# A change to a kernel

A Trainium2 kernel in raw Bass. Each change is traced through the code before it is run; then its result is given, and at the end why.

## The inputs

From the reference program:

~~~python
D_MODEL = 1024
BATCH = 1
SEQ = 256
DEPTH = 2
CHUNK = 64
N_A_LAYERS = DEPTH // 2
N_B_LAYERS = DEPTH - N_A_LAYERS
MIX_WIDTH = D_MODEL
MEM_TOKENS = 256
MEM_HEADS = 4
MEM_WIDTH = D_MODEL // 4
MEM_HEAD_DIM = MEM_WIDTH // MEM_HEADS
A_WIDTH = MIX_WIDTH - MEM_WIDTH
A_HEADS = 4
A_HEAD_DIM = A_WIDTH // A_HEADS
A_CONV = 4
B_HEAD_DIM = 64
B_HEADS = A_WIDTH // B_HEAD_DIM
B_WIDTH = B_HEADS * B_HEAD_DIM
BAND_CHUNKS = 9
BAND = BAND_CHUNKS * CHUNK
KV_PAD = BAND - CHUNK
MAX_REL = 128
REL_SIZE = MAX_REL + CHUNK
D_FF = ((8 * D_MODEL // 3 + 127) // 128) * 128
FFN_CONV = 3
A_IN = 4 * A_WIDTH + 2 * A_HEADS + MEM_WIDTH
B_IN = B_WIDTH + MEM_WIDTH
EPS = 1e-6
GRID_W = 64
CTX_LEN = 256
NA_HEADS = 8
NA_HEAD_DIM = 64
NA_WIDTH = NA_HEADS * NA_HEAD_DIM
NA_KH = 8
NA_KW = 16
HG_HEADS = 4
HG_KEY_DIM = 128
HG_VAL_DIM = 128
HG_KEY = HG_HEADS * HG_KEY_DIM
HG_VAL = HG_HEADS * HG_VAL_DIM
HG_CHUNK = 32
D_FF_2 = 2816
CONV_W = 3
N_EVEN = (DEPTH + 1) // 2
N_ODD = DEPTH // 2
def setup_inputs(seed=0):
    out = dict(first_inputs(seed))
    for name, value in second_inputs(seed + 1).items():
        if name != "x":
            out[name + "_2"] = value
    return out
def setup_inputs(seed=0):
    import zlib
    import numpy as np
    out = dict(_drawn_inputs(seed))
    spreads = {}
    factors = {'a_conv_b': 6.293,
     'ffn_conv_b': 3.687,
     'norm_mix_w_2': 4.556,
     'norm_ffn_w_2': 5.873,
     'na_rpb_2': 8.0,
     'hg_lb_logits_2': 8.0,
     'hg_norm_w_2': 8.0,
     'od_conv_b_2': 64.0,
     'ffn_conv_b_2': 8.0,
     'final_norm_w_2': 8.228}
    for name, (base, spread) in spreads.items():
        noise = np.random.default_rng([zlib.crc32(name.encode()), seed]).standard_normal(out[name].shape)
        drawn = base * np.exp(spread * noise) if base else spread * noise
        out[name] = __import__('jax').numpy.asarray(drawn.astype(out[name].dtype))
    for name, factor in factors.items():
        out[name] = (out[name] * factor).astype(out[name].dtype)
    return out
~~~

## The kernel

This version passes the check below. Parts that the changes do not touch are left out, as marked.

~~~python
import concourse.bass as bass
from concourse import mybir
from contextlib import ExitStack
FP = mybir.dt.float32
FR = mybir.dt.float32r
U32 = mybir.dt.uint32
ACT = mybir.ActivationFunctionType
ALU = mybir.AluOpType
AXX = mybir.AxisListType.X
P = 128
D = 1024
KB = D // P
T = 256
EPS = 1e-6
FF = 2816
NI = FF // 256
RING = 3
NEG = -1e30
MH, MD = 4, 192
BH = 12
HGH = 4
CH = 32
# ... lines 23 to 26 left out
def beside(order, prefix):
    out = []
    for n, name in enumerate(order):
        if name == "ada":
            out.append((f"{prefix}{order[:n].count(name)}", 1, "ada", None))
        elif name not in order[:n]:
            kind = "tm" if name[:-1] in ("kv_v", "a_v") else "fm"
            out.append((name, 1, kind, "lat2" if name.startswith("b_q") else "lat"))
    return out
STREAM = [
    ("mk0", 1, "fm", "ctx"), ("mv0", 1, "tm", "ctx"), ("mk1", 1, "fm", "ctx"), ("mv1", 1, "tm", "ctx"),
    ("a_qm", 1, "fm", "lat"), *beside(A_BESIDE, None), ("a_qk", 4, "fm", "lat"), ("a_o", 3, "fm", "lat"),
# ... lines 39 to 47 stand in the diff
class Job:
    def __init__(self, unit, kind, half, src, number, banked):
        self.unit, self.kind, self.half, self.src = unit, kind, half, src
        self.number, self.banked = number, banked
def plan():
    jobs, unit, number, banked, last, ada, seen, split = {}, 0, 0, 0, [], {}, 0, [0]
    for name, units, kind, src in STREAM:
# ... lines 55 to 66 left out
        jobs[name] = out
# ... lines 68 to 71 left out
        return ("g", "u")[u]
    return ("g", "u", "down")[(u - 2) % 3] if u < 3 * NI - 1 else "down"
# ... lines 74 to 79 stand in the diff
        if name == "ada":
            out[n] = ("ada", f"{prefix}{order[:n].count(name)}")
        else:
            out[n] = (order[:n].count(name), JOBS[name][0])
# ... lines 84 to 87 left out
for _n, _w in [("mix_g", 16), ("ffn_g", 16), ("kv_g", 8), ("fin_g", 8), ("mix_w2", 16), ("ffn_w2", 16),
               ("fin_w2", 8), ("a_conv", 60), ("a_head", 6), ("ffn_conv", 4 * NI * 8), ("od_conv", 32),
               ("ada_b", 96), ("hg_lb", 16), ("hg_w", 4), ("cc", 16), ("gate_b", 8)]:
    VECS[_n] = (_at, _w)
    _at += _w
# ... lines 93 to 99 stand in the diff
HCONS = {"m_f": (0, T), "m_b": (T, T), "scan_f": (512, 512), "scan_b": (1024, 512)}
def build(nc, io, out):
    JN = JOBS
    with ExitStack() as ctx:
        def sb(name, shape, dt=FP):
            return ctx.enter_context(nc.sbuf_tensor(name, shape, dt))
        def sem(name):
            return ctx.enter_context(nc.semaphore(name))
# ... lines 108 to 120 left out
        ones = sb("ones", [P, P])
        gw = sb("gw", [P, KB, 8])
        lb = sb("lb", [P, 4, 2, HGH])
        rs = sb("rs", [P, T])
        var = sb("var", [P, T])
# ... lines 126 to 130 left out
        def area(at, *shape):
            n = 1
            for s in shape:
                n *= s
            assert at + n <= arena_floats, (at, n)
            a = arena[:, at:at + n]
            if len(shape) == 1:
                return a
            if len(shape) == 2:
                return a.rearrange("p (a b) -> p a b", b=shape[1])
            return a.rearrange("p (a b c) -> p a b c", b=shape[1], c=shape[2])
# ... lines 142 to 147 left out
        s_am = [idle(1536, T), idle(1792, T)]
# ... lines 149 to 181 left out
        hf = [area(0, HGH, 512), area(2048, HGH, 512)]
        hv = area(4096, 4, 512)
        hq = area(6144, HGH, T)
        hg = area(7168, HGH, T)
# ... lines 186 to 188 left out
        s_q = [area(11264 + T * i, T) for i in range(2)]
        s_k = [area(11776 + T * i, T) for i in range(2)]
# ... lines 191 to 200 stand in the diff
        ogc = area(2048, 2, T)
        ocu = area(2560, 2, T)
        ocv = area(3072, 2, T)
        def vc(name, c=0, n=1):
            at = VECS[name][0] + c
            return vec[:, at:at + n]
        def cn(name):
            if name in HCONS:
                return idle(*HCONS[name])
            at, w = CONS[name]
            return con[:, at:at + w]
        def psum(name):
            return ctx.enter_context(nc.psum_tensor(name, [P, 512], FP))
        L = [psum("L0"), psum("L1")]
        Dn = [psum(f"D{i}") for i in range(4)]
        M0 = psum("M0")
        N0 = psum("N0")
        ident = cn("ident")
# ... lines 219 to 221 left out
        def tile(h, qb, q, k, w, v, mix, bufs, bias=None, nb=0, needs=None):
            pr = (h % 2) * 64
            return dict(w=w, pr=pr, qb=qb, mix=mix + h // 2, bias=bias, nb=nb, v=v, p=bufs[0], needs=needs,
                        t=bufs[1], q=q[pr:pr + 64, h // 2, qb * P:qb * P + P], k=k(slice(pr, pr + 64), h // 2, w))
        def memory_tiles(layer, q, bufs, needs):
            return [tile(h, qb, q, lambda p, c, w: mkv[p, layer, 0, c * T:c * T + w], T,
                         [mkv[:, layer, 1, kb * 256 + h * 64:kb * 256 + h * 64 + 64] for kb in range(2)],
                         6, bufs, needs=needs) for h in range(4) for qb in range(2)]
        T_A = memory_tiles(0, qm, (a_p, a_t), "a_qm")
        T_B = memory_tiles(1, bqm, (b_p, b_t), "b_qm") + \
            [tile(h, qb, bq, lambda p, c, w: bk[p, c, 0:w], P * (qb + 1),
# ... lines 233 to 239 stand in the diff
        NARROW = ([Dn[0], Dn[1]], [Dn[2]], [N0[:, 0:T], Dn[3][:, 0:T]])
        WIDE = ([Dn[0], Dn[1], L[1]], [Dn[2], Dn[3]], [N0[:, 0:T], L[0][:, 0:T]])
        ld = {n: sem(f"ld_{n}") for n in ("x", "mem", "vec", "con", "gate", "ctx", "band", "nbias", "hcons")}
        raw_full = [sem(f"raw_full{i}") for i in range(RING)]
        raw_used = [sem(f"raw_used{i}") for i in range(RING)]
        unit_hi = sem("unit_hi")
        job_done, job_evac = sem("job_done"), sem("job_evac")
        out_done = sem("out_done")
        dve_step, act_step = sem("dve_step"), sem("act_step")
        R = {n: sem(n) for n in (
            "ones_set", "cc_ready", "rows_clear", "ada_out", "ada_turned", "ctx_hi", "ctx_lo", "sq_done", "ss_done", "rv_done", "rs_done", "t_done",
            "h_hi_done", "h_lo_done", "x_ready", "mod_ready", "q_silu", "o_sig",
            "gate_tm", "gate_sum", "gate_T", "gate_in", "gate_e", "gate_l", "row_ready", "em_exp", "em_ready",
            "acol_T", "acol_ready", "ml_s", "ml_arg", "ml_e", "ml_mask", "ml_p", "ml_num", "ml_sq", "ml_ss",
            "ml_post", "ml_rv", "ml_rs", "ml_h", "mix_hi_done", "mix_lo_done", "ffn_act", "hdh_done", "hdl_done", "down_done",
# ... lines 255 to 262 left out
        def evacuated(name):
            j = JOBS[name][0]
            return j.banked
        def stored(name):
            return JOBS[name][-1].banked + 1
# ... lines 268 to 273 left out
        def _(sp):
# ... lines 275 to 282 left out
            for v in range(whole * RING, NU):
                sp.wait_ge(*used(v - RING))
                sp.dma_start(raw[v % RING][:], io["units"][v]).then_inc(raw_full[v % RING], 16)
# ... lines 286 to 290 left out
        def _(gp):
            def windows(ap, pattern):
                return bass.AP(tensor=ap.tensor, offset=ap.offset, ap=pattern)
            nc.gpsimd.memset(ones[:], 1.0).then_inc(R["ones_set"], 1)
            gp.wait_ge(ld["con"], 16)
            for h in range(MH):
                gp.wait_ge(R["ml_e"], h + 1)
                for c in (0, T):
                    nc.gpsimd.tensor_tensor(m_e[:, c:c + P], m_e[:, c:c + P], cn("causal"), ALU.mult) \
                        .then_inc(R["ml_mask"], 1)
            gp.wait_ge(R["rs_done"], 3)
            for h in range(BH):
                for qb in range(2):
                    w = P * (qb + 1)
                    gp.dma_start(band[:, h, P * qb:P * qb + w],
                                 windows(io["relx"][h, P * (1 - qb):256], [[1, P], [1, w]])) \
                        .then_inc(ld["band"], 16)
            gp.wait_ge(R["hdl_done"], 2 * NI)
            gp.dma_start(ctxx, io["ctx"]).then_inc(ld["ctx"], 16)
# ... lines 310 to 328 stand in the diff
                act.wait_ge(*used(j.unit))
                if copied[0]:
                    act.wait_ge(R["ada_turned"], copied[0])
                A.activation(ada_row[:], m_rows, ACT.Copy).then_inc(R["ada_out"], 1)
                copied[0] += 1
            def upto(v):
                while made[0] <= min(v, NU - 1):
                    if made[0] not in ADA_UNITS:
                        hi(made[0])
                    made[0] += 1
            def jobs(name, after=None):
                for n, j in enumerate(JOBS[name]):
                    upto(j.unit + 2)
                    if after:
                        act.wait_ge(job_evac, j.banked + 1)
                        after(n, j)
# ... lines 345 to 347 left out
            def root():
                stats[0] += 1
                act.wait_ge(R["rv_done"], stats[0])
                A.activation(rs[:], var[:], ACT.Sqrt).then_inc(R["rs_done"], 1)
# ... lines 352 to 356 left out
            def apply(shift=None, col=0, before=None):
                base = KB * applied[0]
                applied[0] += 1
                if before:
                    act.wait_ge(job_done, before)
                for k in range(KB):
                    act.wait_ge(R["t_done"], base + k + 1)
                    dst = h_hi[:, k, col:col + T]
# ... lines 365 to 370 left out
            def attention(tl, t0, g0, banks, beside={}, after={}):
                n = len(tl)
                SB_, PT_, OB = banks
                for i in range(n + 5):
                    if i < n:
# ... lines 376 to 379 left out
                        A.activation(a["p"][g % 3][:, 0:a["w"]], SB_[g % len(SB_)][:, 0:a["w"]], ACT.Exp,
                                     bias=small[g % 3][:, 0:1], accum_out=small[g % 3][:, 1:2]) \
# ... lines 382 to 394 left out
                    kind, j = beside.get(i, (None, None))
# ... lines 396 to 399 left out
                    kind, j = beside.get(i - 2, (None, None))
# ... lines 401 to 460 left out
            def q_silu(n, j):
                dst = (aq if n < 3 else ak)[:, 2 * (n % 3):2 * (n % 3) + 2, :]
                A.activation(dst, m_y[n % 2], ACT.Silu).then_inc(R["q_silu"], 1)
            def o_sig(n, j):
                dst = ao[:, 2 * n:2 * n + 2, :]
# ... lines 466 to 476 left out
            for h in range(MH + 1):
# ... lines 478 to 482 left out
                if h:
# ... lines 484 to 487 left out
                    A.activation(m_sq[:, 0, :], Dn[2][:, 0:T], ACT.Square).then_inc(R["ml_sq"], 1)
# ... lines 489 to 494 left out
            A.activation(m_v, m_v, ACT.Sqrt).then_inc(R["ml_rs"], 1)
# ... lines 496 to 516 left out
            stat(ctxx, lambda i: (ld["ctx"], 16))
            act.wait_ge(R["mod_ready"], 1)
# ... lines 519 to 538 stand in the diff
                s = e % 2
                if e < 2 * HGH:
                    act.wait_ge(R["hg_fg"], e + 1)
                    A.activation(s_b[s], s_fg[s], ACT.Ln).then_inc(R["hg_g"], 1)
                if 0 < e <= 2 * HGH:
# ... lines 544 to 546 left out
                    A.activation(s_kt.rearrange("p a b -> p (a b)"), Dn[1][:], ACT.Copy).then_inc(R["hg_kdt"], 1)
                    rows_out()
                if e < 2 * HGH:
# ... lines 550 to 552 left out
                    A.activation(s_q[s], s_b[s][:, 0:T], ACT.Exp).then_inc(R["hg_e"], 1)
                    A.activation(s_k[s], s_b[s][:, 0:T], ACT.Exp, scale=-1.0).then_inc(R["hg_e"], 1)
                    ends = s_b[s][:, CH - 1:T:CH] if s == 0 else s_b[s][:, 0:T:CH]
                    A.activation(s_dec[s][:], ends, ACT.Exp).then_inc(R["hg_e"], 1)
                    act.wait_ge(R["hg_bd"], e + 1)
                    A.activation(s_bd[s], s_bd[s], ACT.Exp).then_inc(R["hg_e"], 1)
                if 0 < e <= 2 * HGH:
# ... lines 560 to 569 stand in the diff
                    A.activation(rs[:], var[:], ACT.Sqrt).then_inc(R["hg_rs"], 1)
                    act.wait_ge(R["hg_h"], h + 1)
# ... lines 572 to 578 stand in the diff
            root()
            apply(lambda k: mod[:, 0, 24 + k, 0:1])
# ... lines 581 to 585 left out
            def o_round(n, j):
                if n % 2:
                    act.wait_ge(R["od_h"], n // 2 + 1)
                    A.activation(mix_hi[:, n - 1:n + 1, :], ocv, ACT.Copy).then_inc(R["mix_hi_done"], 1)
# ... lines 590 to 596 left out
        def _(dve):
            V = nc.vector
            steps, made, stats, applied, rounded = [0], [0], [0], [0], [0]
            def step(ins):
                ins.then_inc(dve_step, 1)
                steps[0] = steps[0] + 1
            def sync():
                dve.wait_ge(dve_step, steps[0])
            def lo(v):
                dve.wait_ge(unit_hi, SPLIT[v] + 1)
                V.tensor_tensor(wlo[v % RING][:], raw[v % RING][:], whi[v % RING][:].bitcast(FP), ALU.subtract) \
                    .then_inc(raw_used[v % RING], 1)
            def upto(v):
                while made[0] <= min(v, NU - 1):
                    if made[0] not in ADA_UNITS:
                        lo(made[0])
                    made[0] += 1
            def bank(j):
                return L[j.banked % 2]
            def jobs(name, evac, after={}):
                for n, j in enumerate(JOBS[name]):
                    upto(j.unit + 2)
                    dve.wait_ge(job_done, j.number + 1)
                    evac(n, j, bank(j)).then_inc(job_evac, 1)
                    if n in after:
                        after[n]()
            def pair(ap):
                return ap.rearrange("p (a b) -> p a b", b=T)
# ... lines 625 to 630 left out
            def apply(g, src=None, dst=None, shift=None, col=0, before=None, to_h=True):
                src = x if src is None else src
                dst = t if dst is None else dst
# ... lines 634 to 665 left out
            def attention(tl, t0, g0, mixbase, banks, beside={}, evac=None, after={}):
                n = len(tl)
                SB_, PT_, OB = banks
                for i in range(n + 4):
# ... lines 670 to 687 left out
                    kind, j = beside.get(i - 1, (None, None))
# ... lines 689 to 695 left out
            def residual(name, gate=None):
                def evac(n, j, b):
                    if gate is None:
                        dst = x[:, 2 * n:2 * n + 2, :]
# ... lines 700 to 704 left out
            def ffn(name, f, offsets, gate=None):
# ... lines 706 to 712 left out
                def tap(i, n):
                    def col(c):
# ... lines 715 to 759 left out
                for n in range(4):
# ... lines 761 to 767 left out
                    else:
                        for c in range(2):
                            dst = x[:, 2 * n + c, :]
# ... lines 771 to 849 left out
            def numerator(h):
                full, half, pr = pieces(h)
# ... lines 852 to 884 left out
            for h in range(MH):
                full, half, pr = pieces(h)
# ... lines 887 to 911 left out
            def mask_band():
                dve.wait_ge(ld["band"], 16 * 2 * BH)
                V.memset(band[64:128, :, 64:128], NEG).then_inc(R["bias_ready"], 1)
                V.memset(band[64:128, :, P + 192:P + 256], NEG).then_inc(R["bias_ready"], 1)
# ... lines 916 to 927 left out
            def modulation(layer, gains):
                dve.wait_ge(R["ada_turned"], 24 * (layer + 1))
                bias = vc("ada_b", 48 * layer, 48).unsqueeze(2).to_broadcast([P, 48, 2])
# ... lines 931 to 943 left out
            stat()
            apply(lambda k: gain[:, 0, k:k + 1], src=ctxx, shift=lambda k: mod[:, 0, k, 1:2], col=T)
# ... lines 946 to 957 stand in the diff
            step(V.tensor_tensor(lb[:, 0], lg[:, 0], lb[:, 2], ALU.subtract))
            V.tensor_tensor(lb[:, 1], lg[:, 1], lb[:, 2], ALU.subtract).then_inc(R["lb_in"], 1)
# ... lines 960 to 966 left out
            step(V.tensor_scalar(lb[:, 3], lb[:, 2], -1.0, 1.0, ALU.mult, ALU.add))
            step(V.memset(s_am[0], 0.0))
# ... lines 969 to 985 stand in the diff
                dve.wait_ge(R["hg_att"], e + 1)
# ... lines 987 to 1005 left out
            def states(e):
# ... lines 1007 to 1012 left out
                for a, b in zip(chunks[:-1], chunks[1:]):
# ... lines 1014 to 1017 left out
                    else:
                        step(ins)
# ... lines 1020 to 1030 stand in the diff
                if i < passes:
                    forget(i)
# ... lines 1033 to 1045 stand in the diff
                    dve.wait_ge(R["mix_hi_done"], MIX["B"] + h + 1)
                    V.tensor_tensor(mix_lo[:, 4 + h, :], hf[0][:, h, T:512], mix_hi[:, 4 + h, :].bitcast(FP),
                                    ALU.subtract).then_inc(R["mix_lo_done"], 1)
# ... lines 1049 to 1072 stand in the diff
            apply(lambda k: gain[:, 2, k:k + 1], shift=lambda k: mod[:, 0, 24 + k, 0:1])
            ffn("ffn2", 2, CENTRED3, lambda k: mod[:, 0, 40 + k, 0:1])
# ... lines 1075 to 1081 left out
            def short_conv(n):
                dve.wait_ge(job_evac, JOBS["o_cu"][2 * n + 1].banked + 1)
                at = VECS["od_conv"][0] + 8 * n
                if n:
                    dve.wait_ge(R["mix_lo_done"], MIX["na"] + n)
# ... lines 1087 to 1090 left out
                dve.wait_ge(R["mix_hi_done"], MIX["na"] + n + 1)
                V.tensor_tensor(mix_lo[:, 2 * n:2 * n + 2, :], ocv, mix_hi[:, 2 * n:2 * n + 2, :].bitcast(FP),
                                ALU.subtract).then_inc(R["mix_lo_done"], 1)
            for n, j in enumerate(JOBS["o_cu"]):
                upto(j.unit + 2)
                dve.wait_ge(job_done, j.number + 1)
                c_or_u(n, j, bank(j)).then_inc(job_evac, 1)
                dve.wait_ge(job_evac, j.banked + 1)
# ... lines 1099 to 1107 left out
        def _(pe):
            mm = nc.tensor.matmul
# ... lines 1110 to 1114 left out
            def job(j, first=False, h_base=None, mixed=None, parts=(0, 1)):
                s = j.unit % RING
                w = [r[s][:].rearrange("p (k n) -> p k n", n=256) for r in (whi, wlo)]
                rows = (mix_hi, mix_lo) if j.src == "mix" else (h_hi, h_lo)
                c0, cw = {"lat": (0, T), "lat2": (T, T), "mix": (0, T), "ctx": (T, T), "both": (0, 512)}[j.src]
                if 0 in parts:
                    pe.wait_ge(*used(j.unit))
                    if j.banked >= 2:
                        pe.wait_ge(job_evac, j.banked - 1)
                b = L[j.banked % 2]
                for part in (0,) if j.kind == "fm2" else parts:
                    for k in range(KB):
                        if first and part == 0 and h_base is not None:
                            pe.wait_ge(R["h_lo_done"], h_base + k + 1)
                        if first and part == 0 and mixed is not None:
                            pe.wait_ge(R["mix_lo_done"], mixed(k))
                        if j.kind in ("fm", "ffn"):
                            dst = b[:, part * T:part * T + T]
                            W = [q[:, k, part * P:part * P + P] for q in w]
                            H = [q[:, k, c0:c0 + cw] for q in rows]
                        elif j.kind == "fm2":
                            dst = b[:]
                            W = [q[:, k, j.half * P:j.half * P + P] for q in w]
                            H = [q[:, k, :] for q in rows]
                        else:
                            dst = b[:, part * 256:part * 256 + 256]
                            at = (c0 if j.kind == "tm" else j.half * T) + part * P
                            W = [q[:, k, at:at + P] for q in rows]
                            H = [q[:, k, :] for q in w]
                        ins = mm3(dst, W, H, k == 0, k == KB - 1)
                if 1 in parts:
                    ins.then_inc(job_done, 1)
            def jobs(name, fresh=False, after={}, mixed=None):
                for n, j in enumerate(JOBS[name]):
                    job(j, n == 0, h_in[0] if fresh else None, mixed)
                    if n == 0 and fresh:
                        h_in[0] += KB
                    if n in after:
                        after[n]()
            def turn(n):
                pe.wait_ge(R["ada_out"], n + 1)
# ... lines 1156 to 1163 stand in the diff
                for i in range(2):
                    for g in range(4):
                        k = 2 * g + i
                        ins = mm(m_rows[32 * g:32 * g + 2, :], sc[:, k, :], raw[v % RING][:, k * 256:k * 256 + 256],
                                 start=i == 0, stop=i == 1)
                ins.then_inc(raw_used[v % RING], 1)
# ... lines 1170 to 1179 left out
            def residual(name, mixed):
                if name == "e_out":
                    pe.wait_ge(R["mix_lo_done"], MIX["na"])
                jobs(name, after={1: lambda: sums(0), 2: lambda: sums(1)}, mixed=mixed)
                sums(2)
                sums(3)
# ... lines 1186 to 1191 stand in the diff
                        if g >= len(SB_):
# ... lines 1193 to 1208 stand in the diff
                        after[i]()
                    if 0 <= i - 2 < n:
# ... lines 1211 to 1218 left out
                    if i >= 3:
# ... lines 1220 to 1225 left out
                        dst = OB[(g0 + gg) % 2][pr:pr + 64, c:c + P]
# ... lines 1227 to 1230 left out
            def ffn(name, f):
                jl = JOBS[name]
                j0, u0, b0 = jl[0].number, jl[0].unit, jl[0].banked
                def chunk(r, i, which):
                    s = (u0 + r) % RING
                    pe.wait_ge(raw_used[s], i + ((u0 + r) // RING + 1))
                    pe.wait_ge(job_evac, i * 2 + (b0 + which - 1))
# ... lines 1238 to 1314 left out
            def scores(h):
                full, half, pr = pieces(h)
# ... lines 1317 to 1336 left out
            for h in range(MH):
                full, half, pr = pieces(h)
# ... lines 1339 to 1345 left out
                weighted(Dn[2][hp, T:512], lambda s: av[:, s, half * P + pr:half * P + pr + 64])
                weighted(Dn[3][:, 0:T], lambda s: ones[:, 0:P]).then_inc(R["ml_num"], 1)
# ... lines 1348 to 1355 stand in the diff
            jobs("kv_k0", fresh=True)
            jobs("b_qm", fresh=True)
# ... lines 1358 to 1360 left out
            ffn("ffn1", 1)
            stat()
# ... lines 1363 to 1377 stand in the diff
                for tb in range(2):
                    mm(Dn[0][:, tb * P:tb * P + P], s_k[d][:, tb * P:tb * P + P], s_q[d][:, tb * P:tb * P + P],
                       start=True, stop=True)
# ... lines 1381 to 1419 stand in the diff
            jobs("o_b", fresh=True)
            jobs("o_cu")
            residual("o_out", lambda k: MIX["na"] + k // 2 + 1)
            ffn("ffn3", 3)
def kernel(**inputs):
# ... lines 1425 to 1433 left out
    def units(w):
        n = w.shape[1] // 256
        return w.reshape(KB, P, n, 256).transpose(2, 1, 0, 3).reshape(n, P, 2048)
# ... lines 1437 to 1444 left out
    ev = [units(e[:, 512 * i:512 * i + 512]) for i in range(8)]
    oc, ou = units(o[:, D:2 * D]), units(o[:, 2 * D:])
    mem_kv = [units(a["mem_w_kv"][l]) for l in range(2)]
    ada = [units(a["ada_w_2"][l]) for l in range(2)]
# ... lines 1449 to 1454 left out
    stream = [
        mem_kv[0], mem_kv[1],
        units(wa[:, 3080:]), units(wa[:, 1536:2304]), units(wa[:, :1536]), units(wa[:, 2304:3072]), ada[0][:8],
        units(a["a_w_out"][0]),
# ... lines 1459 to 1465 stand in the diff
    ]
    def taps(w, b, order):
        return np.concatenate([cols(w[list(order)]).transpose(0, 2, 1), cols(b)[:, :, None]], axis=2)
# ... lines 1469 to 1486 left out
    same = (q // CH) == (k // CH)
# ... lines 1488 to 1495 left out
    cc = np.arange(64)[None, :]
    consts = {
        "ident": np.eye(P, dtype=f32), "flip": np.eye(P, dtype=f32)[::-1], "causal": (q <= k).astype(f32),
# ... lines 1499 to 1510 stand in the diff
        "units": np.concatenate(stream), "hcons": hcons, "relx": relx, "nax": nax,
    }
    nc = bacc.Bacc("TRN2", target_bir_lowering=False, num_devices=1)
    io = {}
    for n in arrays:
        arrays[n] = np.ascontiguousarray(arrays[n])
        io[n] = nc.dram_tensor(f"in_{n}", arrays[n].shape, FP, kind="ExternalInput").ap()
# ... lines 1518 to 1522 left out
~~~

## The check

Each version is built for the chip and then run in the instruction-level simulator with its race detector on. The run must end, and the outputs must be finite and agree with the reference within bounds. A version can fail by a data race, a semaphore race, a deadlock, NaN or inf, wrong values, a read of memory that it has not written, or a refusal by the build. The simulator fills memory that was never written with NaN and refuses most reads of bytes that still belong to an earlier tile.

## Change 1, to the kernel above

~~~diff
--- before.py
+++ after.py
@@ -39,9 +39,14 @@
     ("ada_a", 8, "ada", None), ("a_out", 4, "fm", "mix"), ("ffn0", 3 * NI, "ffn", "lat"),
     ("kv_k0", 1, "fm", "lat"), ("b_qm", 1, "fm", "lat2"), *beside(B_BESIDE, "ada_b"),
     ("b_out", 4, "fm", "mix"), ("ffn1", 3 * NI, "ffn", "lat"),
-    ("e_ff", 2, "fm2", "both"), ("e_fb", 2, "fm2", "both"), ("e_hi", 2, "tm2", "both"),
-    ("e_hq", 2, "fm", "lat"), ("e_hg", 2, "fm", "lat"), ("ada_h", 24, "ada", None),
-    ("e_nq", 2, "fm", "lat"), ("e_nk", 2, "fm2", "both"), ("e_nv", 2, "tm2", "both"),
+    ("e_ff0", 1, "fm2", "both"), ("e_fb0", 1, "fm2", "both"), ("e_hi0", 1, "tm2", "both"), ("e_hq0", 1, "fm", "lat"),
+    ("e_ff1", 1, "fm2", "both"), ("ada_h0", 3, "ada", None),
+    ("e_hg0", 1, "fm", "lat"), ("e_hq1", 1, "fm", "lat"), ("ada_h1", 3, "ada", None),
+    ("e_fb1", 1, "fm2", "both"), ("ada_h2", 3, "ada", None),
+    ("e_hi1", 1, "tm2", "both"), ("ada_h3", 3, "ada", None),
+    ("e_hg1", 1, "fm", "lat"), ("e_nk0", 1, "fm2", "both"), ("ada_h4", 6, "ada", None),
+    ("e_nk1", 1, "fm2", "both"), ("ada_h5", 6, "ada", None),
+    ("e_nq", 2, "fm", "lat"), ("e_nv", 2, "tm2", "both"),
     ("e_out", 4, "fm", "mix"), ("ffn2", 3 * NI, "ffn", "lat"),
     ("o_b", 4, "fm", "lat"), ("o_cu", 8, "fm", "lat"), ("o_out", 4, "fm", "mix"), ("ffn3", 3 * NI, "ffn", "lat"),
 ]
@@ -74,6 +79,12 @@
 JOBS, NU, LAST, ADA, SPLIT = plan()
 MODS = [(n, j) for n in ADA for j in JOBS[n]]
 ADA_UNITS = {j.unit for _, j in MODS}
+def prior_job(v):
+    same = [u for u in range(v % RING, v, RING) if u not in ADA_UNITS]
+    return LAST[same[-1]] if same else 0
+H_BESIDE = [JOBS["e_ff1"], JOBS["e_hg0"] + JOBS["e_hq1"], JOBS["e_fb1"], JOBS["e_hi1"],
+            [JOBS["e_hg1"][0], JOBS["e_nk0"][0]], [JOBS["e_nk0"][1]], [JOBS["e_nk1"][0]], [JOBS["e_nk1"][1]]]
+H_ADA = ADA["ada_h0"]
 def pieces_beside(order, prefix):
     out = {}
     for n, name in enumerate(order):
@@ -93,7 +104,7 @@
 NVEC = _at
 CONS = {}
 _at = 0
-for _n, _w in [("ident", 128), ("flip", 128), ("causal", 128), ("row4", 4), ("fold", 2), ("na", 64)]:
+for _n, _w in [("ident", 128), ("flip", 128), ("causal", 128), ("row4", 4), ("fold", 2)]:
     CONS[_n] = (_at, _w)
     _at += _w
 NCON = _at
@@ -191,10 +202,10 @@
         s_kt = area(12288, 4, P)
         s_st = area(12800, NCH, P)
         s_vb = area(13824, 2, 512)
-        nbias = area(0, 48, 64)
-        nq = area(3072, 4, T)
-        nk = area(4096, 4, 512)
-        nv = area(6144, 4, 512)
+        nk = [hf[0][:, 0, :], hf[1][:, 0, :], hf[0][:, 1, :], hf[1][:, 1, :]]
+        nv = hv
+        nq = hq
+        nbias = area(10752, 48, 64)
         n_p = [area(8192 + 512 * i, 512) for i in range(3)]
         n_t = [area(9728 + 512 * i, 512) for i in range(2)]
         ogb = area(0, KB, T)
@@ -233,7 +244,7 @@
                   [bv[:, kb, h * 64:h * 64 + 64] for kb in range(qb + 1)], 0, (b_p, b_t),
                   band[:, h, P * qb:P * qb + P * (qb + 1)], P * (qb + 1), f"b_q{h // 4}")
              for h in range(BH) for qb in range(2)]
-        T_N = [tile(h, qb, nq, lambda p, c, w: nk[p, c, 0:w], 512,
+        T_N = [tile(h, qb, nq, lambda p, c, w: nk[c][p, 0:w], 512,
                     [nv[:, kb, h * 64:h * 64 + 64] for kb in range(4)], 0, (n_p, n_t),
                     nbias[:, h * 6 + 2 - 2 * qb:h * 6 + 6 - 2 * qb, :].rearrange("p a b -> p (a b)"), T)
                for h in range(8) for qb in range(2)]
@@ -310,19 +321,15 @@
             gp.wait_ge(R["h_lo_done"], KB * 7)
             gp.dma_start(t[:].rearrange("p k n -> p (k n)")[:, 0:1536], io["hcons"]).then_inc(ld["hcons"], 16)
             gp.wait_ge(R["mix_lo_done"], MIX["hg"])
-            for half in range(2):
-                for h in range(8):
-                    gp.dma_start(nbias[64 - 64 * half:128 - 64 * half, 6 * h:6 * h + 6, :],
-                                 windows(io["nax"][h, 1 - half, 0:64], [[1, 64], [127, 6], [1, 64]])) \
-                        .then_inc(ld["nbias"], 16)
+            gp.dma_start(nbias, io["nax"]).then_inc(ld["nbias"], 16)
         @block.scalar
         def _(act):
             A = nc.scalar
             made, stats, applied, copied = [0], [0], [0], [0]
             def hi(v):
                 act.wait_ge(raw_full[v % RING], 16 * (v // RING + 1))
-                if v >= RING:
-                    act.wait_ge(job_done, LAST[v - RING])
+                if prior_job(v):
+                    act.wait_ge(job_done, prior_job(v))
                 A.activation(whi[v % RING][:], raw[v % RING][:], ACT.Copy).then_inc(unit_hi, 1)
             def rows_out():
                 name, j = MODS[copied[0]]
@@ -519,20 +526,16 @@
             apply(lambda k: mod[:, 0, k, 1:2], T)
             stat(x, lambda i: (R["t_done"], KB * 5 + 2 * i + 2))
             apply(lambda k: mod[:, 0, k, 0:1])
-            def f_sig(d):
-                def run(n, j):
-                    A.activation(hf[d][:, n, :], hf[d][:, n, :], ACT.Sigmoid).then_inc(R["hgf_sig"], 1)
-                return run
-            def hq_silu(dst):
-                def run(n, j):
-                    A.activation(dst[:, 2 * n:2 * n + 2, :], dst[:, 2 * n:2 * n + 2, :], ACT.Silu) \
-                        .then_inc(R["hgq_silu"], 1)
-                return run
-            jobs("e_ff", f_sig(0))
-            jobs("e_fb", f_sig(1))
-            jobs("e_hi")
-            jobs("e_hq", hq_silu(hq))
-            jobs("e_hg", hq_silu(hg))
+            def f_sig(d, h):
+                A.activation(hf[d][:, h, :], hf[d][:, h, :], ACT.Sigmoid).then_inc(R["hgf_sig"], 1)
+            def silu(a):
+                A.activation(a, a, ACT.Silu).then_inc(R["hgq_silu"], 1)
+            def of(name, half=0):
+                act.wait_ge(job_evac, JOBS[name][half].banked + 1)
+            jobs("e_ff0", lambda n, j: f_sig(0, n if j.half == 0 else 1))
+            jobs("e_fb0", lambda n, j: f_sig(1, n if j.half == 0 else 1))
+            jobs("e_hi0")
+            jobs("e_hq0", lambda n, j: silu(hq[:, 0:2, :]))
             act.wait_ge(R["lb_in"], 1)
             A.activation(lb[:, 0:2], lb[:, 0:2], ACT.Exp).then_inc(R["lb_exp"], 1)
             for e in range(2 * HGH + 2):
@@ -560,10 +563,29 @@
                     rows_out()
                 if e == 2 * HGH:
                     upto(JOBS["e_nq"][0].unit + 1)
+                if e < 2 * HGH:
+                    upto(H_BESIDE[e][-1].unit)
+                if e == 2:
+                    for h in (2, 3):
+                        of("e_ff1", h - 2)
+                        f_sig(0, h)
+                if e == 3:
+                    of("e_hg0")
+                    silu(hg[:, 0:2, :])
+                    of("e_hq1")
+                    silu(hq[:, 2:4, :])
+                if e == 4:
+                    for h in (2, 3):
+                        of("e_fb1", h - 2)
+                        f_sig(1, h)
+                if e == 6:
+                    of("e_hg1")
+                    silu(hg[:, 2:4, :])
                 if e >= 2 and e % 2 == 0:
                     h = e // 2 - 1
                     act.wait_ge(R["hg_o"], e)
-                    A.activation(hf[0][:, h, 0:T], L[h % 2][:, 0:T], ACT.Square).then_inc(R["hg_sq"], 1)
+                    A.activation(hf[1][:, h, 0:T], N0[:, 0:T], ACT.Copy).then_inc(R["hg_sq"], 1)
+                    A.activation(hf[0][:, h, 0:T], N0[:, 0:T], ACT.Square).then_inc(R["hg_sq"], 1)
                 if e >= 3 and e % 2 == 1:
                     h = (e - 3) // 2
                     act.wait_ge(R["hg_rv"], h + 1)
@@ -572,7 +594,6 @@
                     A.activation(mix_hi[:, 4 + h, :], hf[0][:, h, T:512], ACT.Copy).then_inc(R["mix_hi_done"], 1)
             rows_out()
             jobs("e_nq")
-            jobs("e_nk")
             jobs("e_nv")
             attention(T_N, len(T_A) + len(T_B), 10, WIDE)
             jobs("e_out", lambda n, j: square(x, n))
@@ -946,12 +967,10 @@
             stat()
             dve.wait_ge(R["h_lo_done"], rounded[0])
             apply(lambda k: gain[:, 1, k:k + 1], shift=lambda k: mod[:, 0, k, 0:1])
-            for d, name in ((0, "e_ff"), (1, "e_fb")):
+            for d, name in ((0, "e_ff0"), (1, "e_fb0")):
                 jobs(name, lambda n, j, b, d=d: V.tensor_copy(hf[d][:, n, :], b[:]))
-            jobs("e_hi", lambda n, j, b: V.tensor_copy(hv[:, 2 * (n % 2):2 * (n % 2) + 2, 256 * (n // 2):256 * (n // 2) + 256],
-                                                       pair(b[:])))
-            jobs("e_hq", lambda n, j, b: V.tensor_copy(hq[:, 2 * n:2 * n + 2, :], pair(b[:])))
-            jobs("e_hg", lambda n, j, b: V.tensor_copy(hg[:, 2 * n:2 * n + 2, :], pair(b[:])))
+            jobs("e_hi0", lambda n, j, b: V.tensor_copy(hv[:, 2 * n:2 * n + 2, 0:256], pair(b[:])))
+            jobs("e_hq0", lambda n, j, b: V.tensor_copy(hq[:, 0:2, :], pair(b[:])))
             lg = vc("hg_lb", 0, 16).rearrange("p (l d h) -> p l d h", l=2, d=2)
             step(V.tensor_tensor(lb[:, 2], lg[:, 0], lg[:, 1], ALU.max))
             sync()
@@ -969,17 +988,18 @@
             step(V.memset(s_am[1], 0.0))
             sync()
             dve.wait_ge(ld["hcons"], 16)
-            dve.wait_ge(R["hgf_sig"], 2 * HGH)
-            dve.wait_ge(R["hgq_silu"], 4)
             chunk_mask = [cn("m_f"), cn("m_b")]
             resets = [cn("scan_f"), cn("scan_b")]
             def values(h):
+                if h == 2:
+                    dve.wait_ge(job_evac, JOBS["e_hi1"][0].banked + 1)
                 for tb in range(2):
                     for c in range(4):
                         V.tensor_scalar(s_vb[:, tb, c * P:c * P + P], hv[:, tb, h * P:h * P + P],
                                         cn("row4")[:, c:c + 1], None, ALU.mult).then_inc(R["hg_vb"], 1)
             def forget(e):
                 h, d = e // 2, e % 2
+                dve.wait_ge(R["hgf_sig"], 4 * (h // 2) + 2 * d + h % 2 + 1)
                 V.tensor_scalar(s_fg[d], hf[d][:, h, :], lb[:, 3, d, h:h + 1], lb[:, 2, d, h:h + 1],
                                 ALU.mult, ALU.add).then_inc(R["hg_fg"], 1)
             def mask(e):
@@ -1020,11 +1040,23 @@
                         sync()
             def decayed(e):
                 h, d = e // 2, e % 2
+                dve.wait_ge(R["hgq_silu"], 1 if h < 2 else 3)
                 dve.wait_ge(R["hg_e"], 4 * e + 4)
                 sync()
                 step(V.tensor_tensor(s_q[d], s_q[d], hq[:, h, :], ALU.mult))
                 step(V.tensor_tensor(s_k[d], s_k[d], s_fg[d][:, 0:T], ALU.mult))
                 V.tensor_tensor(s_bd[d], s_bd[d], s_fg[d], ALU.mult).then_inc(R["hg_kd"], 1)
+            homes = {}
+            for n in range(2):
+                homes[JOBS["e_ff1"][n]], homes[JOBS["e_fb1"][n]] = hf[0][:, 2 + n, :], hf[1][:, 2 + n, :]
+                homes[JOBS["e_hi1"][n]] = hv[:, 2 * n:2 * n + 2, 256:512]
+                homes[JOBS["e_nk0"][n]], homes[JOBS["e_nk1"][n]] = nk[n], nk[2 + n]
+                homes[JOBS[f"e_hg{n}"][0]] = hg[:, 2 * n:2 * n + 2, :]
+            homes[JOBS["e_hq1"][0]] = hq[:, 2:4, :]
+            def store(j):
+                dve.wait_ge(job_done, j.number + 1)
+                b = bank(j)[:]
+                V.tensor_copy(homes[j], b if j.kind == "fm2" else pair(b)).then_inc(job_evac, 1)
             values(0)
             passes = 2 * HGH
             for i in range(passes + 3):
@@ -1033,13 +1065,16 @@
                 if i >= 4 and i % 2 == 0:
                     h = i // 2 - 2
                     dve.wait_ge(R["hg_rs"], h + 1)
-                    step(V.scalar_tensor_tensor(hf[1][:, h, 0:T], L[h % 2][:, 0:T], vc("hg_w", h), rs[:],
+                    dve.wait_ge(R["hgq_silu"], 2 if h < 2 else 4)
+                    step(V.scalar_tensor_tensor(hf[1][:, h, 0:T], hf[1][:, h, 0:T], vc("hg_w", h), rs[:],
                                                 ALU.mult, ALU.mult))
                     sync()
                     V.tensor_tensor(hf[0][:, h, T:512], hf[1][:, h, 0:T], hg[:, h, :], ALU.mult) \
                         .then_inc(R["hg_h"], 1)
                 if i < passes:
                     decays(i)
+                if 1 < i <= passes + 1 and len(H_BESIDE[i - 2]) == 2:
+                    store(H_BESIDE[i - 2][1])
                 if 0 < i <= passes:
                     mask(i - 1)
                 if i >= 4 and i % 2 == 0:
@@ -1049,24 +1084,22 @@
                 if i >= 3 and i % 2:
                     h = (i - 3) // 2
                     dve.wait_ge(R["hg_ss"], h + 1)
-                    step(V.tensor_scalar(var[:], N0[:, 0:T], 1.0 / P, EPS, ALU.mult, ALU.add))
+                    step(V.tensor_scalar(var[:], N0[:, T:512], 1.0 / P, EPS, ALU.mult, ALU.add))
                     sync()
                     V.reciprocal(var[:], var[:]).then_inc(R["hg_rv"], 1)
                 if 0 < i <= passes:
+                    store(H_BESIDE[i - 1][0])
                     states(i - 1)
                 if i < passes:
                     decayed(i)
+                    upto(H_BESIDE[i][-1].unit)
                 if i and i % 2 == 0 and i < passes:
                     values(i // 2)
             upto(JOBS["e_nq"][0].unit + 1)
             modulation(1, [(3, 8, 0, "mix_w2", KB), (4, 32, 0, "ffn_w2", KB)])
             jobs("e_nq", lambda n, j, b: V.tensor_scalar(nq[:, 2 * n:2 * n + 2, :], pair(b[:]), 0.125, None, ALU.mult))
-            jobs("e_nk", lambda n, j, b: V.tensor_copy(nk[:, n, :], b[:]))
             jobs("e_nv", lambda n, j, b: V.tensor_copy(nv[:, 2 * (n % 2):2 * (n % 2) + 2, 256 * (n // 2):256 * (n // 2) + 256],
                                                        pair(b[:])))
-            dve.wait_ge(ld["nbias"], 16 * 16)
-            V.tensor_tensor(nbias, nbias, cn("na").unsqueeze(1).to_broadcast([P, 48, 64]), ALU.add) \
-                .then_inc(R["bias_ready"], 1)
             attention(T_N, len(T_A) + len(T_B), 10, MIX["hg"], WIDE)
             residual("e_out", lambda k: mod[:, 0, 16 + k, 0:1])
             stat()
@@ -1156,8 +1189,8 @@
                 for c in range(2):
                     ins = mm(m_cols[:, 2 * n + c, :], ada_row[:, c * P:c * P + P], cn("fold"), start=True, stop=True)
                 ins.then_inc(R["ada_turned"], 1)
-            def modulate(name, u, first=False):
-                v, n = JOBS[name][u].unit, ADA[name] + u
+            def modulate(n, first=False):
+                v = MODS[n][1].unit
                 if not first:
                     turn(n - 1)
                 pe.wait_ge(raw_full[v % RING], 16 * (v // RING + 1))
@@ -1186,6 +1219,7 @@
             def attention(tl, t0, g0, mixbase, banks, beside={}, after={}):
                 n = len(tl)
                 SB_, PT_, OB = banks
+                wide = banks is WIDE
                 for i in range(n + 3):
                     if i < n:
                         a, g = tl[i], t0 + i
@@ -1193,16 +1227,16 @@
                             pe.wait_ge(R["at_exp"], g - len(SB_) + 1)
                         if a["needs"]:
                             pe.wait_ge(job_evac, stored(a["needs"]))
-                        if a["bias"] is not None:
+                        if a["bias"] is not None and not wide:
                             pe.wait_ge(R["bias_ready"], 2)
                         b = SB_[g % len(SB_)]
                         ins = mm(b[:, 0:a["w"]], a["q"], a["k"], start=True, stop=a["bias"] is None)
                         if a["bias"] is not None:
-                            ins = mm(b[:, 0:a["nb"]], cn("flip"), a["bias"], start=False, stop=True)
+                            ins = mm(b[:, 0:a["nb"]], ident if wide else cn("flip"), a["bias"], start=False, stop=True)
                         ins.then_inc(R["at_sc"], 1)
                     kind, j = beside.get(i, (None, None))
                     if kind == "ada":
-                        modulate(j, 0, j.endswith("_b0"))
+                        modulate(ADA[j], j.endswith("_b0"))
                     elif kind is not None:
                         job(j, parts=(kind,))
                     if i in after:
@@ -1348,8 +1382,8 @@
                 pe.wait_ge(R["ml_sq"], 2 * h + 2)
                 mm(N0[:, 0:T], ones[:, 0:P], m_sq[:, 0, :], start=True, stop=False)
                 mm(N0[:, 0:T], ones[hp, 0:P], m_sq[hp, 1, :], start=False, stop=True).then_inc(R["ml_ss"], 1)
-                modulate("ada_a", 2 * h, h == 0)
-                modulate("ada_a", 2 * h + 1)
+                modulate(2 * h, h == 0)
+                modulate(2 * h + 1)
             turn(7)
             residual("a_out", lambda k: MIX["memA"] + (k // 3 + 1 if k < 6 else 0))
             ffn("ffn0", 0)
@@ -1363,15 +1397,14 @@
             stat()
             h_in[0] += KB
             pe.wait_ge(R["mod_ready"], 1)
-            jobs("e_ff", fresh=True)
-            jobs("e_fb")
-            jobs("e_hi")
-            jobs("e_hq")
-            jobs("e_hg")
-            pe.wait_ge(job_evac, evacuated("e_nq"))
+            jobs("e_ff0", fresh=True)
+            jobs("e_fb0")
+            jobs("e_hi0")
+            jobs("e_hq0")
+            pe.wait_ge(job_evac, stored("e_hi0"))
             def head_sums(h):
-                pe.wait_ge(R["hg_sq"], h + 1)
-                mm(N0[:, 0:T], ones[:, 0:P], hf[0][:, h, 0:T], start=True, stop=True).then_inc(R["hg_ss"], 1)
+                pe.wait_ge(R["hg_sq"], 2 * h + 2)
+                mm(N0[:, T:512], ones[:, 0:P], hf[0][:, h, 0:T], start=True, stop=True).then_inc(R["hg_ss"], 1)
             for e in range(2 * HGH):
                 h, d = e // 2, e % 2
                 pe.wait_ge(R["hg_kd"], e + 1)
@@ -1381,39 +1414,44 @@
                 for b in range(4):
                     ins = nc.tensor.transpose(Dn[1][:, b * P:b * P + P], s_bd[d][:, b * P:b * P + P], ident)
                 ins.then_inc(R["hg_att"], 1)
-                modulate("ada_h", 3 * e, e == 0)
+                modulate(H_ADA + 3 * e, e == 0)
+                job(H_BESIDE[e][0])
                 if d == 0 and h:
                     head_sums(h - 1)
                 pe.wait_ge(R["hg_kdt"], e + 1)
                 if d == 0:
                     pe.wait_ge(R["hg_vb"], 8 * h + 8)
+                if e == 4:
+                    pe.wait_ge(job_evac, stored("e_hi1"))
                 for tb in range(2):
                     mm(Dn[1][:, 0:P], s_kt[:, 2 + tb, :], hv[:, 2 + tb, h * P:h * P + P], start=tb == 0,
                        stop=tb == 1)
                 for tb in range(2):
                     ins = mm(Dn[2 + tb][:], s_kt[:, tb, :], s_vb[:, tb, :], start=True, stop=True)
                 ins.then_inc(R["hg_u"], 1)
-                modulate("ada_h", 3 * e + 1)
+                modulate(H_ADA + 3 * e + 1)
+                if len(H_BESIDE[e]) == 2:
+                    job(H_BESIDE[e][1])
                 pe.wait_ge(R["hg_am"], e + 1)
                 pe.wait_ge(R["hg_st"], e + 1)
-                if d == 0 and h >= 2:
-                    pe.wait_ge(R["hg_h"], h - 1)
+                if d == 0 and h:
+                    pe.wait_ge(R["hg_sq"], 2 * h)
                 for tb in range(2):
-                    mm(L[h % 2][:, tb * P:tb * P + P], hv[:, tb, h * P:h * P + P], s_am[d][:, tb * P:tb * P + P],
+                    mm(N0[:, tb * P:tb * P + P], hv[:, tb, h * P:h * P + P], s_am[d][:, tb * P:tb * P + P],
                        start=d == 0 and tb == 0, stop=False, skip_group_check=True)
                 for c in range(NCH):
-                    ins = mm(L[h % 2][:, c * CH:c * CH + CH], s_st[:, c, :], s_q[d][:, c * CH:c * CH + CH],
+                    ins = mm(N0[:, c * CH:c * CH + CH], s_st[:, c, :], s_q[d][:, c * CH:c * CH + CH],
                              start=False, stop=d == 1 and c == NCH - 1, skip_group_check=True)
                 ins.then_inc(R["hg_o"], 1)
-                modulate("ada_h", 3 * e + 2)
+                modulate(H_ADA + 3 * e + 2)
+            job(JOBS["e_nq"][0])
             head_sums(HGH - 1)
             turn(47)
+            job(JOBS["e_nq"][1])
+            jobs("e_nv")
             pe.wait_ge(R["mix_lo_done"], MIX["hg"])
-            jobs("e_nq")
-            jobs("e_nk")
-            jobs("e_nv")
             pe.wait_ge(job_evac, evacuated("e_out"))
-            pe.wait_ge(R["bias_ready"], 3)
+            pe.wait_ge(ld["nbias"], 16)
             attention(T_N, len(T_A) + len(T_B), 10, MIX["hg"], WIDE)
             residual("e_out", lambda k: MIX["hg"] + min(k + 1, 4))
             ffn("ffn2", 2)
@@ -1459,7 +1497,9 @@
         ffn_units(up[0][:, FF:], up[0][:, :FF], a["ffn_w_down"][0]),
         np.stack([kv[0], bw[3]] + [by_name[n] for n in dict.fromkeys(side)]), units(a["b_w_out"][0]),
         ffn_units(up[1][:, FF:], up[1][:, :FF], a["ffn_w_down"][1]),
-        ev[4], ev[5], ev[6], ev[3], ev[7], ada[1], ev[0], ev[1], ev[2], units(a["ev_w_out_2"][0]),
+        ev[4][:1], ev[5][:1], ev[6][:1], ev[3][:1], ev[4][1:], ada[1][:3], ev[7][:1], ev[3][1:], ada[1][3:6],
+        ev[5][1:], ada[1][6:9], ev[6][1:], ada[1][9:12], ev[7][1:], ev[1][:1], ada[1][12:18], ev[1][1:], ada[1][18:],
+        ev[0], ev[2], units(a["ev_w_out_2"][0]),
         ffn_units(up2[0][:, :FF], up2[0][:, FF:], a["ffn_w_down_2"][0]),
         units(o[:, :D]), np.stack([oc, ou], 1).reshape(8, P, 2048), units(a["od_w_out_2"][0]),
         ffn_units(up2[1][:, :FF], up2[1][:, FF:], a["ffn_w_down_2"][1]),
@@ -1499,12 +1539,14 @@
         "m_f": np.tile((same & (q <= k)).astype(f32), (1, 2)), "m_b": np.tile((same & (q >= k)).astype(f32), (1, 2)),
         "scan_f": scan_f, "scan_b": scan_b, "row4": (i[:, None] // CH == np.arange(4)[None]).astype(f32),
         "fold": (i[:, None] % 32 == np.arange(2)[None]).astype(f32),
-        "na": np.where((cc >= start) & (cc < start + 16), 0, NEG).astype(f32)[::-1],
     }
     cons = np.concatenate([consts[n] for n in CONS], axis=1)
     hcons = np.concatenate([consts[n] for n in HCONS], axis=1)
     relx = np.pad(a["b_rel_bias"][0][:, ::-1], ((0, 0), (127, 193)), mode="edge")
-    nax = np.pad(a["na_rpb_2"][0][:, 4:11, :], ((0, 0), (0, 0), (48, 48)))
+    rpb = np.pad(a["na_rpb_2"][0][:, 4:11, :], ((0, 0), (0, 0), (48, 48)))
+    row, col = (1 - i // 64)[:, None, None] + np.arange(6)[None, :, None], (63 - c[:, None, None]) + cc[None]
+    inside = ((cc >= start) & (cc < start + 16))[:, None, None, :]
+    nax = np.where(inside, rpb[:, row, col].transpose(1, 0, 2, 3), f32(NEG)).reshape(P, 48, 64)
     arrays = {
         "x": rows(a["x"][0]), "mem": rows(a["mem"][0]), "ctx": rows(a["ctx_2"][0]),
         "vecs": vecs, "cons": cons, "gate": wa[:, 3072:3080].reshape(KB, P, 8).transpose(1, 0, 2),
~~~

### Trace

**Step 1. The diff in order.**
- STREAM: the hg projections, e_nk and ada_h are split into one-unit groups in a new order.
- `prior_job`, `H_BESIDE` and `H_ADA` are added. CONS loses "na".
- nk now lives in heads 0 and 1 of hf, nv is hv, nq is hq, and nbias moves to arena 10752..13824.
- GpSimd: nbias comes from one DMA, so `ld["nbias"]` reaches 16.
- ACT: `hi` waits on `prior_job`. Sigmoid and Silu move into the e loop. Copy and Square read N0, giving two `hg_sq` increments per head.
- DVE: `homes` and `store` are added, with waits inside `forget`, `decayed` and `values`. var reads N0[:, T:512]. The nbias add is removed.
- PE: `modulate(n)` takes a global number. Jobs sit inside the pass loop, the output group moves from L to N0, and e_nq[0] is issued before `head_sums(3)`.
- Host: unit order and nax follow.

**Step 2. Unit order against the host.** Numbered from e_ff0: ff0 0, fb0 1, hi0 2, hq0 3, ff1 4, ada 5-7, hg0 8, hq1 9, ada 10-12, fb1 13, ada 14-16, hi1 17, ada 18-20, hg1 21, nk0 22, ada 23-28, nk1 29, ada 30-35, nq 36-37, nv 38-39. The host lists ev[4][:1], ev[5][:1], ev[6][:1], ev[3][:1], ev[4][1:], ada[1][:3], ev[7][:1], ev[3][1:] and so on to ada[1][18:], ev[0], ev[2]. The two match. ada_h has 3+3+3+3+6+6 = 24 units. PE runs `H_ADA + 3 * e` to `+ 2` for eight passes, which is also 24.

**Step 3. Can whi be overwritten early?** Ada units never write whi. For unit 13, slots 10 and 7 are ada, so `prior_job` picks unit 4, whose last job is ff1[1] in pass 0. For 37 it picks 22, which ends with nk0[1] in pass 5. PE issues jobs in number order, so the job_done count identifies the job. Closed.

**Step 4. Semaphore counts.** hgf_sig: ff0 gives 1 and 2, fb0 3 and 4, ff1 5 and 6, fb1 7 and 8. `4 * (h // 2) + 2 * d + h % 2 + 1` asks 1, 3, 2, 4 for the first four passes, then 5, 7, 6, 8. hgq_silu: hq0 1, hg0 2, hq1 3, hg1 4. `decayed` asks 1 or 3 and the gate asks 2 or 4. Both agree.

**Step 5. N0 shared by outputs and sums.** Does PE write outputs while DVE reads the sums? For head 0, `head_sums(0)` runs in pass 2 and DVE reads N0[:, T:512] at i=3. Output pass 2 waits for `hg_st` at 3, the count for `states(2)`, which DVE runs later in i=3. The increment itself lies in left-out lines. ACT's two reads of N0 are ordered by `hg_sq` reaching `2 * h + 2` or `2 * h`. The start=True of `head_sums` clears the bank's has_written bits, as the Trainium skill's PSUM page states, but it runs between groups, never between passes 2h and 2h+1.

**Step 6. nk over hf.** nk0[0] is stored at i=6 into hf[0][:,0,:]. Head 0's last reader is the mix_lo subtraction at i=4, after mix_hi_done. nk0[1] goes to hf[1][:,0,:] at i=6, and its last read was at i=4. nk1[0] is stored at i=7 and nk1[1] at i=8, while head 1 finished at i=6. No overlap in time.

**Step 7. nbias placement.** n_t ends at 9728+1024 = 10752 and nbias ends at 10752+3072 = 13824, where s_vb begins. It covers s_bd[1], s_q, s_k, s_kt and s_st. The DMA waits for `MIX["hg"]`, which follows head 3's mix_lo and hence output pass 7.

**Step 8. First pass, can it stall?** PE e=0 runs ff1[0] and ff1[1]; unit 4 was split by `upto(j.unit + 2)` of e_hi0, which reaches 4. DVE stores ff1[0] at i=1 and ff1[1] at i=2 after `decays(2)`. At PE e=1, hg0 needs ff1[0] evacuated and hq1 needs ff1[1]. ACT at e=1 splits 8 and 9, whose raw slots were freed by ada units 5 and 6 in PE e=0. DVE splits them at the end of i=1. The printed waits advance.

**Step 9. Middle pass, e=4.** hg1 and nk0 are units 21 and 22. Their raw slots are freed by ada 18 and 19 in pass 3. PE waits for `stored("e_hi1")`, whose second store is at DVE i=5 after `decays(5)`. `forget(5)` needs hgf_sig 7, from ACT e=4 after fb1[1] was stored at i=4. The printed part closes; the body of `decays` is left out.

**Step 10. The end of the loop.** PE after pass 7:
`job(JOBS["e_nq"][0])`, `head_sums(HGH - 1)`, `turn(47)`.
`job` with part 0 executes `pe.wait_ge(*used(j.unit))` for unit 36. Who raises it? For unit 36, which is not ada, raw_used comes only from DVE's `lo(v)`, which also writes the wlo slot that the job reads.
When does DVE reach lo(36)? The e_hq0 jobs reach unit 5. The loop's `upto(H_BESIDE[i][-1].unit)` runs only for i < 8 and ends at i=7 with unit 29. The next is `upto(JOBS["e_nq"][0].unit + 1)`, after the loop `for i in range(passes + 3)`, that is after i=10.

**Step 11. Can DVE get past i=9?** At i=9, h = (9-3)//2 = 3 and DVE executes `dve.wait_ge(R["hg_ss"], h + 1)`, a wait for 4. hg_ss comes from `head_sums` only: heads 0, 1 and 2 in passes 2, 4 and 6 give 3. The fourth is `head_sums(3)`, placed after `job(JOBS["e_nq"][0])` on PE. So PE waits for lo(36), DVE reaches lo(36) only after hg_ss 4, and hg_ss 4 stands behind PE's wait.
Does ACT's split break this? ACT does `upto(JOBS["e_nq"][0].unit + 1)` at e=8, but `hi` increments unit_hi, not raw_used. Can another increment satisfy `used(36)`? Slot reuse gives one increment per unit, and unit 39 is not loaded until 36 is used. The TensorE page of the Trainium skill lets only LDWEIGHTS be pulled ahead, with matmuls in program order, so a later `head_sums` cannot pass the blocked wait.

**Step 12. Left-out lines.** The definition of `used` and the bodies of `decays`, `mask` and `states` are partly hidden. The DVE loop's own body is printed, and the retained upto after it shows where the nq split belongs. The old PE order issued `head_sums(3)` before any e_nq job, so this cycle is new.

**Step 13. Weighing.** Layout, counts and N0 sharing close on the printed lines. The cycle of steps 10 and 11 occurs on every schedule: PE stands at unit 36's wait, DVE at hg_ss 4 in i=9, and ACT at e=9 on hg_rv 4. The forecast is a deadlock before the third attention begins.

Verdict before the run: it deadlocks (chance of passing: 4 in 100).

### Result

The version deadlocked.

~~~text
DeadlockException: Deadlock detected!
simulate(): machine quiescent with 9 timeline(s) still parked — deadlock:
  Core 0: DVE waits for PE, PE waits for DVE.
  The program has branches, so an instruction said to be still to come may never run.
  Core 0: DVE is stuck at I-3269 (TensorScalarPtr, kernel.py:1087): hg_ss (Sem194) is 3 and must be >= 4. PE I-9207 (Matmult, kernel.py:1407) would add 1, but comes 49 instructions after I-9157, where PE is stuck.
  Core 0: PE is stuck at I-9157 (EventSemaphore, just before kernel.py:1146): raw_used2 (Sem114) is 53 and must be >= 54. DVE I-3280 (TensorTensor, kernel.py:628) would add 1, but comes 6 instructions after I-3269, where DVE is stuck; 15 more instructions would add to it.
  Core 0: SP is stuck at I-12033 (FusedRegOps, just before kernel.py:292): raw_used2 (Sem114) is 53 and must be >= 54. DVE I-3280 (TensorTensor, kernel.py:628) would add 1, but comes 6 instructions after I-3269, where DVE is stuck; 15 more instructions would add to it.
  Core 0: PL is stuck at I-153 (DMACopy, kernel.py:324): mix_lo_done (Sem163) is 15 and must be >= 16. DVE I-3278 (TensorTensor, kernel.py:1082) would add 1, but comes 5 instructions after I-3269, where DVE is stuck; 8 more instructions would add to it.
  Core 0: ACT is stuck at I-1242 (Activation, kernel.py:592): hg_rv (Sem195
~~~

## Trying a fix

Steps 10 and 11 found this cycle. DVE's `hg_ss` at 3 of 4 is their wait at i=9, and PE's `raw_used2` at 53 of 54 is their `used` of e_nq[0]; the missing increment is `lo`'s. A split on DVE before i=9 keeps the new PE order.

~~~diff
--- before.py
+++ after.py
@@ -1094,4 +1094,6 @@
                     decayed(i)
                     upto(H_BESIDE[i][-1].unit)
+                if i == passes:
+                    upto(JOBS["e_nq"][0].unit + 1)
                 if i and i % 2 == 0 and i < passes:
                     values(i // 2)
~~~

At i=8 DVE now splits both e_nq units after mask(7) and states(7). ACT splits them at e=8, and their raw slots are freed by ada units 33 and 34 in pass 7, so the new `unit_hi` waits need nothing that DVE does later. PE can then issue e_nq[0] and head_sums(3). The later `upto` finds both units made. What remains is the risk of a fault in the tail or third attention, which the deadlock hid. Chance of passing: 82 in 100.

The patched version passed the check.

The pass confirms that the moved split closes the cycle, and it shows no second fault behind the deadlock; the patched version was not run on a chip. The patch cures the fault. It gives up none of the change: PE still issues e_nq[0] before `head_sums(HGH - 1)`. The `upto` after DVE's loop now has nothing to make. Putting `head_sums(HGH - 1)` back before `job(JOBS["e_nq"][0])` on PE would break this cycle too, but it would take back that part of the new order.

## Why change 1 failed

The deciding rule comes from the code: a job that is not ada waits for DVE's split of its unit, here `lo(v)`, so DVE must reach that split without anything PE issues after the job. The old order was safe because `head_sums(HGH - 1)` preceded every e_nq job. A chip would hang too (not run): the waits are real, and the Trainium skill's page on debugging hangs names unsatisfiable semaphore waits as a cause.

The trace in hindsight. The forecast was right. Steps 10 and 11 decided it.

Step 1 is false in "e_nk and ada_h are split into one-unit groups": the ada_h groups have 3 or 6 units. Its "Sigmoid and Silu move into the e loop" is too wide: the Sigmoids of e_ff0 and e_fb0 and the Silu of e_hq0 stay before the loop. Step 9 is false in "needs hgf_sig 7, from ACT e=4 after fb1[1] was stored at i=4": count 7 follows e_fb1's first half, stored at i=3; the second half gives 8.

Steps 5, 9 and 12 leaned on left-out bodies. The failing run reached i=9, which settles the doubt about stalls in the earlier passes (steps 8 and 9). The patched version's pass bears out the layout, the counts and the sharing of N0 under the check.

To carry over. When a job is moved ahead of another instruction on PE, find where DVE makes the split that the job waits for, and check that DVE needs nothing from the instructions now behind the job before that point.
